# A change to a kernel

A Trainium2 kernel in raw Bass. Each change is traced through the code before it is run; then its result is given, and at the end why.

## The inputs

From the reference program:

~~~python
D_MODEL = 2048
BATCH = 1
SEQ = 256
DEPTH = 2
HEAD_DIM = 128
N_ATTN_HEADS = D_MODEL // (2 * HEAD_DIM)
N_CONV_GROUPS = D_MODEL // (2 * HEAD_DIM)
D_ATTN = N_ATTN_HEADS * HEAD_DIM
D_CONV = N_CONV_GROUPS * HEAD_DIM
D_MIX = D_ATTN + D_CONV
D_IN = 3 * D_ATTN + 3 * D_CONV
SPLIT_POINTS = (D_ATTN, 2 * D_ATTN, 3 * D_ATTN, 3 * D_ATTN + D_CONV, 3 * D_ATTN + 2 * D_CONV)
D_FF = 4 * D_MODEL
CONV_WIDTH = 3
DILATED_CONFIGS = ((128, 1), (512, 4), (2048, 16))
BAND_BLOCK = 128
ROPE_THETA = 10000.0
DEEPNORM_ALPHA = (2 * DEPTH) ** 0.25
DEEPNORM_BETA = (8 * DEPTH) ** -0.25
MOD_SCALE = 0.1
LN_EPS = 1e-5
RMS_EPS = 1e-6
NEG_INF = -1e30
kernel_name = "hymba_dilated_attn_shortconv_deepnorm_adaln"
_drawn_inputs = setup_inputs
def setup_inputs(seed: int = 0) -> dict:
    key = jax.random.key(seed)
    ks = jax.random.split(key, 16)
    f32 = jnp.float32
    col_scale = jnp.ones((D_IN,), f32).at[2 * D_ATTN:3 * D_ATTN].set(DEEPNORM_BETA)
    return {
        "x": jax.random.normal(ks[0], (BATCH, SEQ, D_MODEL), f32),
        "c": jax.random.normal(ks[1], (BATCH, D_MODEL), f32),
        "w_in": jax.random.normal(ks[2], (DEPTH, D_MODEL, D_IN), f32) * (D_MODEL ** -0.5) * col_scale,
        "conv_w": jax.random.normal(ks[3], (DEPTH, CONV_WIDTH, D_CONV), f32) * (CONV_WIDTH ** -0.5),
        "mix_norm_g": 1.0 + 0.02 * jax.random.normal(ks[4], (DEPTH, D_MIX), f32),
        "w_out": jax.random.normal(ks[5], (DEPTH, D_MIX, D_MODEL), f32) * (D_MIX ** -0.5) * DEEPNORM_BETA,
        "w_mod": jax.random.normal(ks[6], (DEPTH, D_MODEL, 6 * D_MODEL), f32) * (D_MODEL ** -0.5) * MOD_SCALE,
        "b_mod": 0.01 * jax.random.normal(ks[7], (DEPTH, 6 * D_MODEL), f32),
        "ln1_g": 1.0 + 0.02 * jax.random.normal(ks[8], (DEPTH, D_MODEL), f32),
        "ln1_b": 0.01 * jax.random.normal(ks[9], (DEPTH, D_MODEL), f32),
        "w_ff1": jax.random.normal(ks[10], (DEPTH, D_MODEL, D_FF), f32) * (D_MODEL ** -0.5) * DEEPNORM_BETA,
        "w_ff2": jax.random.normal(ks[11], (DEPTH, D_FF, D_MODEL), f32) * (D_FF ** -0.5) * DEEPNORM_BETA,
        "ln2_g": 1.0 + 0.02 * jax.random.normal(ks[12], (DEPTH, D_MODEL), f32),
        "ln2_b": 0.01 * jax.random.normal(ks[13], (DEPTH, D_MODEL), f32),
    }
def setup_inputs(seed=0):
    import zlib
    import numpy as np
    out = dict(_drawn_inputs(seed))
    spreads = {}
    factors = {'mix_norm_g': 5.493, 'ln1_b': 3.199, 'ln2_b': 3.284}
    for name, (base, spread) in spreads.items():
        noise = np.random.default_rng([zlib.crc32(name.encode()), seed]).standard_normal(out[name].shape)
        drawn = base * np.exp(spread * noise) if base else spread * noise
        out[name] = __import__('jax').numpy.asarray(drawn.astype(out[name].dtype))
    for name, factor in factors.items():
        out[name] = (out[name] * factor).astype(out[name].dtype)
    return out
~~~

## The kernel

This version passes the check below. Parts that the changes do not touch are left out, as marked.

~~~python
from contextlib import ExitStack
import numpy as np
import concourse.bass as bass
from concourse import mybir
F32 = mybir.dt.float32
F32R = mybir.dt.float32r
ALU = mybir.AluOpType
ACT = mybir.ActivationFunctionType
AX_X = mybir.AxisListType.X
P = 128
D = 2048
SEQ = 256
T = SEQ // P
DEPTH = 2
HEADS = 8
FF = 4 * D
LN_EPS, RMS_EPS, NEG_INF = 1e-5, 1e-6, -1e30
ALPHA = float((2 * DEPTH) ** 0.25)
SCALE = float(P) ** -0.5
KC = D // P
GK = 2
GROUPS = KC // GK
# ... lines 23 to 28 stand in the diff
BLOCKS = FF // D
U_LAYER = U_MIX + 2 * BLOCKS * (D // NCOL)
SLAB = 1024
SC = SLAB // P
# ... lines 33 to 39 stand in the diff
MOD_LAYER = MIX_SLABS + 8
HEAD_AT = [[20 + 24 * g + 2 * h for h in range(4)] for g in range(2)]
Q_AT = [10, 34]
K_AT = [18, 42]
O_AT = [35, 59]
Z_AT = [66, 90]
# ... lines 46 to 53 stand in the diff
        nonlocal n
        at[name] = n
        n += count
    for layer in range(DEPTH):
        modded = layer < DEPTH - 1
        if layer == 0:
            add("start", START_SLABS)
        add(("fill", 2 * layer), 8)
        side = []
        for g in range(2):
            side += [(Q_AT[g], "q", 2, g), (K_AT[g], "k", 2, g), (O_AT[g], "o", 2, g)]
            side += [(HEAD_AT[g][h] + 3, "p", 1, 4 * g + h) for h in range(4)]
            side += [(Z_AT[g], "z", 2, g), (B_AT[g], "b", 2, g), (R_AT[g], "r", 2, g)]
        side += [(p, "red", 1, i) for i, p in enumerate(RED_AT)] + [(GATE_AT, "gate", 4, 0)]
        for _, name, count, i in sorted(side):
            add((name, layer, i), count)
        add(("red", layer, 5), 1)
        add(("fill", 2 * layer + 1), 8)
        add(("loop", layer), 3 * (8 + 2 * modded))
        add(("last h0", layer), 2)
        add(("last gate", layer), 4)
        add(("last h1", layer), 6)
        if modded:
            add(("last red", layer), 2)
    return at
def build(nc, x, cond_c, ln_cols, w_in, w_out, w_ff1, w_ff2, w_mod, b_mod, conv_w, mix_g, ln1_g, ln1_b,
          ln2_g, ln2_b, cos, sin, mask, ident, out):
    JOB = transpose_jobs()
    ctx = ExitStack()
    with ctx:
        def sb(name, shape, dt=F32):
# ... lines 85 to 91 stand in the diff
        u_lo = sb("u_lo", [P, KC, SEQ], F32R)
        m_hi = sb("m_hi", [P, KC, SEQ], F32R)
# ... lines 94 to 100 stand in the diff
        utmp = Z[:, 0:1024].rearrange("p (s n) -> p s n", s=2)
        hid = Z[:, 1024:2048].rearrange("p (t n) -> p t n", t=T)
        lngb = Z[:, 4096:8192].rearrange("p (s a n) -> p s a n", s=4, a=2)
        acc = Z[:, 4096:8192].rearrange("p (t n) -> p t n", t=T)
        S = Z[:, 0:768].rearrange("p (s n) -> p s n", s=2)
        PT = Z[:, 768:1536].rearrange("p (s n) -> p s n", s=2)
        rtmp = Z[:, 1536:2048]
# ... lines 108 to 123 left out
        mod_col = sb("mod_col", [P, SLABS * SC])
        mod_b = sb("mod_b", [P, SLABS * SC])
        mixg = sb("mixg", [P, DEPTH * KC])
        cw = sb("cw", [P, DEPTH * 3 * 8])
        cc_in = sb("cc_in", [P, KC])
        cc_e = sb("cc_e", [P, KC])
        cond = sb("cond", [P, KC])
        lnc = sb("lnc", [P, DEPTH * 4 * KC])
        u_scale = sb("u_scale", [P, KC])
        u_shift = sb("u_shift", [P, KC])
# ... lines 134 to 137 left out
        rst = sb("rst", [P, 8])
        nt = sb("nt", [P, 8])
        nmu = sb("nmu", [P, T])
        mx = sb("mx", [P, 2])
        nmx = sb("nmx", [P, 2, 2])
        rsum = sb("rsum", [P, 8])
        rinv = sb("rinv", [P, 8])
        ssq = sb("ssq", [P, 8])
        banks = [ctx.enter_context(nc.psum_tensor(f"bank{i}", [P, NCOL], F32)) for i in range(8)]
        pacc = [banks[0:2], banks[2:4]]
        tb = banks[4:6]
# ... lines 149 to 157 stand in the diff
        pair_used = sem("pair_used")
        mod_used = sem("mod_used")
        cond_exp = sem("cond_exp")
        cond_ready = sem("cond_ready")
        ones_ready = sem("ones_ready")
        acc_read = [sem(f"acc_read{i}") for i in range(2)]
        t_done = sem("t_done")
        t_read = [sem(f"t_read{i}") for i in range(2)]
        split_hi = sem("split_hi")
        split_ready = sem("split_ready")
        s_done = sem("s_done")
        s_read = sem("s_read")
        o_done = sem("o_done")
        o_read = sem("o_read")
        max_ready = sem("max_ready")
        exp_ready = sem("exp_ready")
        rope_ready = sem("rope_ready")
        rinv_ready = sem("rinv_ready")
        o_ready = sem("o_ready")
        var_ready = sem("var_ready")
        sd_ready = sem("sd_ready")
        sq_ready = sem("sq_ready")
# ... lines 180 to 185 stand in the diff
        act_step = sem("act_step")
        dve_step = sem("dve_step")
        stored = sem("stored")
        block = ctx.enter_context(nc.Block())
        def norm_index(fill):
            return 6 * ((fill - 1) // 2) + (4 if fill % 2 else 5)
        def at(b, per, const):
            return const if b is None else b * per + const
        def wait_job(eng, n):
            eng.wait_ge(t_done, n + 1)
        @block.sync
        def _(sp):
            small = [(idn[:], ident), (cs[:], cos), (sn[:], sin), (msk[:], mask), (mod_b[:], b_mod),
                     (mixg[:], mix_g), (cw[:], conv_w), (cc_in[:], cond_c), (lnc[:], ln_cols)]
            for dst, src in small:
                sp.dma_start(dst, src).then_inc(small_in, 16)
# ... lines 202 to 216 stand in the diff
                        load(w_in, (u + layer * U_IN) * GROUPS + j, u + base, j)
                with sp.Fori(0, U_OUT) as u:
                    for j in range(GROUPS):
                        load(w_out, (u + layer * U_OUT) * GROUPS + j, u + (base + U_IN), j)
                with sp.Fori(0, BLOCKS) as b:
                    for half, weights in enumerate((w_ff1, w_ff2)):
                        for u in range(4):
                            for j in range(GROUPS):
                                load(weights, (b * 4 + (layer * 4 * BLOCKS + u)) * GROUPS + j,
                                     b * 8 + (base + U_MIX + 4 * half + u), j)
            for s in range(4):
                sp.wait_ge(x_ready, 4 * (2 * DEPTH - 1) + s + 1)
                sp.dma_start(out.rearrange("(t p) n -> p t n", p=P)[:, :, s * NCOL:(s + 1) * NCOL],
                             xt[:, :, s * NCOL:(s + 1) * NCOL]).then_inc(stored, 16)
            sp.wait_ge(stored, 16 * 4)
        @block.gpsimd
        def _(pool):
            def chunk(row):
                return w_mod[bass.ds(row, 1), :, :].rearrange("a p n -> p a n")
            for k in range(8):
                pool.dma_start(start_raw[:, k:k + 1, :], chunk(k)).then_inc(start_in[k], 16)
            with pool.Fori(1, 2 * START_SLABS) as r:
                for k in range(8):
# ... lines 240 to 251 stand in the diff
            def sync(ins):
                ins.then_inc(act_step, 1)
# ... lines 254 to 263 stand in the diff
                wait_job(act, job)
                if affine is None:
                    act.wait_ge(split_ready, n - 1)
                    nc.scalar.activation(utmp[:, slot, :], tb[bank][:], ACT.Copy).then_inc(t_read[bank], 1)
                else:
                    if not (isinstance(n, int) and n < 2):
                        act.wait_ge(split_ready, n - 1)
                    for c in range(2):
                        scale, bias = affine(chunk + c)
                        ins = nc.scalar.activation(utmp[:, slot, c * SEQ:(c + 1) * SEQ],
                                                   tb[bank][:, c * SEQ:(c + 1) * SEQ], ACT.Identity,
                                                   bias=bias, scale=scale)
                    ins.then_inc(t_read[bank], 1)
            def split_high(read, slot, bank, dst, chunk):
                act.wait_ge(t_read[bank], read)
                nc.scalar.activation(dst[:, chunk:chunk + 2, :], utmp[:, slot, :], ACT.Copy).then_inc(split_hi, 1)
# ... lines 280 to 285 left out
            def load_gb(fill):
                g, b = (ln1_g, ln1_b) if fill % 2 else (ln2_g, ln2_b)
                layer = (fill - 1) // 2
                for s in range(4):
                    for a, src in enumerate((g, b)):
                        act.dma_start(lngb[:, s, a, :], src[layer:layer + 1, s * NCOL:(s + 1) * NCOL]
                                      .to_broadcast([P, NCOL])).then_inc(gb_in[s], 16)
# ... lines 293 to 302 stand in the diff
            def fill_unit(fill, unit, side):
                if fill:
                    deviation(norm_index(fill))
                    normalise(fill, 0)
                    normalise(fill, 1)
                if fill == 0:
                    act.wait_ge(norm_ready, 1)
                fill_job(fill, 0)
                fill_job(fill, 1)
                if fill:
                    normalise(fill, 2)
                fill_job(fill, 2)
                fill_job(fill, 3)
                for j in range(GROUPS):
                    ahead(unit, j)
                    if j == 0 and fill:
                        normalise(fill, 3)
# ... lines 320 to 323 left out
            def relu_square(b, u0):
                par = u0 % 2
                act.wait_ge(pair_used, at(b, 64, 8 * u0 + 8))
                for t in range(T):
                    ins = nc.scalar.activation(hid[:, t, :], pacc[par][t][:], ACT.Relu)
                ins.then_inc(acc_read[par], 1)
                act.wait_ge(acc_read[par], at(b, 4, u0 // 2 + 1))
                nc.scalar.activation(hid[:], hid[:], ACT.Square).then_inc(hid_ready, 1)
            def mixer(layer):
                base = U_LAYER * layer
                def side(u, j):
                    p = 8 * u + j
                    for g in range(2):
                        for name, at, dst in (("q", Q_AT[g], QT), ("k", K_AT[g], KT)):
                            if p == at:
                                for i in range(2):
                                    job = JOB[(name, layer, g)] + i
                                    wait_job(act, job)
                                    nc.scalar.activation(dst[:, 2 * i:2 * i + 2, :], tb[job % 2][:],
                                                         ACT.Copy).then_inc(t_read[job % 2], 1)
                        if p == 8 * (3 * g + 2) + 7:
                            act.wait_ge(pair_used, 8 * (base + u + 1))
                            for t in range(T):
                                ins = nc.scalar.activation(V[:, t, :], pacc[u % 2][t][:], ACT.Copy)
                            ins.then_inc(acc_read[u % 2], 1)
                        for h in range(4):
                            head = 8 * layer + 4 * g + h
                            start = HEAD_AT[g][h]
                            if p == start + 1:
                                act.wait_ge(max_ready, head + 1)
                                for t in range(T):
                                    sl = S[:, h % 2, t * P:(1 + 2 * t) * P]
                                    ins = nc.scalar.activation(sl, sl, ACT.Exp, bias=nmx[:, h % 2, t:t + 1],
                                                               accum_out=rsum[:, 4 * t + h:4 * t + h + 1])
                                ins.then_inc(exp_ready, 1)
                            if p == start + 3:
                                job = JOB[("p", layer, 4 * g + h)]
                                wait_job(act, job)
                                nc.scalar.activation(PT[:, h % 2, :], tb[job % 2][:, 0:3 * P],
                                                     ACT.Copy).then_inc(t_read[job % 2], 1)
                            if p == start + 5:
                                act.wait_ge(o_done, 10 * layer + 4 * g + h + 1)
                                act.wait_ge(rinv_ready, head + 1)
                                for t in range(T):
                                    nc.scalar.activation(junk[:, t, :], obank[:, t * P:(t + 1) * P], ACT.Square,
                                                         scale=rinv[:, 4 * t + h:4 * t + h + 1],
                                                         accum_out=ssq[:, 4 * t + h:4 * t + h + 1])
                                nc.scalar.activation(O[:, :, h * P:(h + 1) * P],
                                                     obank[:, 0:T * P].rearrange("p (t n) -> p t n", t=T),
                                                     ACT.Copy).then_inc(o_read, 1)
                        if p == HEAD_AT[g][3] + 6:
                            deviation(6 * layer + g)
                        if p == O_AT[g]:
                            for i in range(2):
                                job = JOB[("o", layer, g)] + i
                                n = SPLITS * layer + 8 + 2 * g + i
                                col = KC * layer
# ... lines 381 to 383 left out
                        if p == 8 * (3 * g + 6) + 7:
                            act.wait_ge(pair_used, 8 * (base + u + 1))
                            for t in range(T):
                                ins = nc.scalar.activation(A[:, t, :], pacc[u % 2][t][:], ACT.Copy)
                            ins.then_inc(acc_read[u % 2], 1)
                        if p == Z_AT[g]:
                            for i in range(2):
                                job = JOB[("z", layer, g)] + i
                                wait_job(act, job)
                                nc.scalar.activation(ZT[:, 2 * i:2 * i + 2, 2:2 + SEQ],
                                                     tb[job % 2][:].rearrange("p (c n) -> p c n", c=2),
                                                     ACT.Copy).then_inc(t_read[job % 2], 1)
                        if p == 8 * (3 * g + 8) + 7:
                            act.wait_ge(pair_used, 8 * (base + u + 1))
                            for t in range(T):
                                ins = nc.scalar.activation(B[:, t, :], pacc[u % 2][t][:], ACT.Copy)
                            ins.then_inc(acc_read[u % 2], 1)
                        if p == B_AT[g]:
# ... lines 402 to 407 left out
                        if p == R_AT[g]:
                            for i in range(2):
# ... lines 410 to 412 left out
                                nc.scalar.activation(m_hi[:, c:c + 2, :], Y[:, 2 * i:2 * i + 2, :],
                                                     ACT.Copy).then_inc(split_hi, 1)
                    if p == GATE_AT:
# ... lines 416 to 419 left out
                for u in range(U_MIX):
                    if u == 0:
                        fill_unit(2 * layer, base, lambda j: side(0, j))
                    else:
                        for j in range(GROUPS):
                            ahead(base + u, j)
                            side(u, j)
            def gate_rows(job0):
                for i in range(4):
                    job = job0 + i
                    wait_job(act, job)
                    nc.scalar.activation(gate[:, i * NCOL:(i + 1) * NCOL], tb[job % 2][:],
                                         ACT.Identity, bias=1.0).then_inc(t_read[job % 2], 1)
            def hidden(layer, b, s, block_no, job0):
                per = 8 + 2 * (layer < DEPTH - 1)
# ... lines 435 to 439 left out
            def mlp(layer):
                base = U_LAYER * layer + U_MIX
                def after_up(j):
                    if j == 7:
                        relu_square(None, base)
                        act.wait_ge(x_ready, 4 * (2 * layer + 1))
                        for t in range(T):
                            nc.scalar.activation(acc[:, t, :], zero[:].to_broadcast([P, D]),
                                                 ACT.Copy).then_inc(acc_zero, 1)
                fill_unit(2 * layer + 1, base, after_up)
                with act.Fori(0, BLOCKS - 1) as b:
                    for v in range(8):
                        for j in range(GROUPS):
                            ahead(b * 8 + (base + 1 + v), j)
                            if v < 4 and j == 2:
                                hidden(layer, b, v, 0, JOB[("loop", layer)] + LOOP_H[v])
# ... lines 456 to 458 left out
                final = layer == DEPTH - 1
                for v in range(7):
                    for j in range(GROUPS):
                        if not (final and v == 6 and j + AHEAD >= GROUPS):
# ... lines 463 to 475 left out
            nc.scalar.activation(cc_e[:], cc_in[:], ACT.Exp, scale=-1.0).then_inc(cond_exp, 1)
            nc.scalar.activation(nsn[:], sn[:], ACT.Copy, scale=-1.0).then_inc(cond_exp, 1)
            for j in range(AHEAD):
                prepare(0, j, first=True)
            for layer in range(DEPTH):
                mixer(layer)
                mlp(layer)
            fill = 2 * DEPTH
            deviation(norm_index(fill))
            for s in range(4):
                normalise(fill, s)
        @block.vector
        def _(dve):
            step = [0]
            def sync(ins):
                ins.then_inc(dve_step, 1)
                step[0] += 1
# ... lines 493 to 499 stand in the diff
            def mod_step(n, k, par, src, arrived, count):
                dve.wait_ge(arrived, count[1])
                a = mod_acc[:, par, :]
                if k == 0:
                    ins = nc.vector.tensor_scalar(a, src, cond[:, 0:1], None, ALU.mult)
                else:
                    dve.wait_ge(mod_used, count[0])
                    ins = nc.vector.scalar_tensor_tensor(out=a, in0=src, scalar=cond[:, k:k + 1], in1=a,
                                                         op0=ALU.mult, op1=ALU.add)
                ins.then_inc(mod_used, 1)
            def mod_next(q, loop=None):
# ... lines 511 to 520 stand in the diff
                    cols = slice(n * SC, (n + 1) * SC)
                    o, b = mod_col[:, cols], mod_b[:, cols]
                else:
                    o, b = mod_col[:, bass.ds(loop_n, SC)], mod_b[:, bass.ds(loop_n, SC)]
                nc.vector.tensor_tensor(o, tb[bank][:, 0:SC], b, ALU.add).then_inc(t_read[bank], 1)
            def split_low(n, src, hi, lo, chunk):
                dve.wait_ge(split_hi, n + 1)
                nc.vector.tensor_tensor(lo[:, chunk:chunk + 2, :], src, hi[:, chunk:chunk + 2, :].bitcast(F32),
                                        ALU.subtract).then_inc(split_ready, 1)
            def utmp_pair(slot):
                return utmp[:, slot, :].rearrange("p (c n) -> p c n", c=2)
# ... lines 532 to 534 left out
            def root(n, width):
                dve.wait_ge(sd_ready, n + 1)
                w = slice(0, width)
                sync(nc.vector.reciprocal(rst[:, w], sd[:, w]))
                sync(nc.vector.tensor_tensor(nt[:, w], rst[:, w], rst[:, w], ALU.mult))
                sync(nc.vector.scalar_tensor_tensor(out=nt[:, w], in0=nt[:, w], scalar=-0.5, in1=ve[:, w],
                                                    op0=ALU.mult, op1=ALU.mult))
                return nc.vector.scalar_tensor_tensor(out=rst[:, w], in0=nt[:, w], scalar=1.5, in1=rst[:, w],
                                                      op0=ALU.add, op1=ALU.mult)
            def statistics(fill, slab=None):
# ... lines 545 to 547 left out
                nc.vector.tensor_scalar(ve[:, 0:T], mv[:, :, 1], LN_EPS, None, ALU.add).then_inc(var_ready, 1)
# ... lines 549 to 551 left out
                if fill < 2 * DEPTH:
                    modulation(fill)
                sync(root(norm_index(fill), T))
                nc.vector.scalar_tensor_tensor(out=nmu[:], in0=mv[:, :, 0], scalar=-1.0, in1=rst[:, 0:T],
                                               op0=ALU.mult, op1=ALU.mult).then_inc(norm_ready, 1)
            def modulation(fill):
                shift = (6 * (fill // 2) + 3 * (fill % 2)) * KC
                sh, scale = mod_col[:, shift:shift + KC], mod_col[:, shift + KC:shift + 2 * KC]
                if fill == 0:
                    nc.vector.tensor_scalar(u_scale[:], scale, 1.0, None, ALU.add)
                    return nc.vector.tensor_copy(u_shift[:], sh)
                col = (4 * ((fill - 1) // 2) + 2 * ((fill - 1) % 2)) * KC
                g, b = lnc[:, col:col + KC], lnc[:, col + KC:col + 2 * KC]
                nc.vector.scalar_tensor_tensor(out=u_scale[:], in0=scale, scalar=1.0, in1=g, op0=ALU.add, op1=ALU.mult)
# ... lines 566 to 576 stand in the diff
                sync(ins)
                for t in range(T):
                    ins = nc.vector.tensor_tensor(xt[:, t, sl], xt[:, t, sl], lngb[:, s, 1, :], ALU.add)
                ins.then_inc(x_ready, 1)
# ... lines 581 to 586 stand in the diff
                    ahead(unit, j)
                    if j in (1, 4):
                        fill_low(fill, 4 if j == 1 else 6)
                        fill_low(fill, 5 if j == 1 else 7)
                    if fill and j in (2, 3, 5, 6):
                        gain(fill, (2, 3, 5, 6).index(j))
                    side(j)
            def residual(unit, par, s, alpha):
                dve.wait_ge(pair_used, 8 * unit + 8)
                sl = slice(s * NCOL, (s + 1) * NCOL)
                for t in range(T):
                    pr = pacc[par][t]
                    ins = nc.vector.tensor_tensor(pr[:], pr[:], gate[:, sl], ALU.mult)
                sync(ins)
                for t in range(T):
                    ins = nc.vector.scalar_tensor_tensor(out=xt[:, t, sl], in0=xt[:, t, sl], scalar=alpha,
                                                         in1=pacc[par][t][:], op0=ALU.mult, op1=ALU.add)
                ins.then_inc(acc_read[par], 1)
                dve.wait_ge(acc_read[par], unit // 2 + 1)
                for t in range(T):
                    ins = nc.vector.bn_stats(stats[:, t, s, :], xt[:, t, sl])
                sync(ins)
            def mixer(layer):
# ... lines 610 to 618 stand in the diff
                            job = JOB[("red", layer, i)]
                            reduced(n, job, job % 2)
                    for g in range(2):
                        for which in range(2):
                            if p == 8 * (3 * g + which) + 7:
                                rotate(u)
                        for h in range(4):
                            head = 8 * layer + 4 * g + h
                            start = HEAD_AT[g][h]
# ... lines 628 to 634 left out
                        if p == HEAD_AT[g][3] + 5:
                            dve.wait_ge(o_read, 8 * layer + 4 * g + 4)
                            nc.vector.tensor_scalar(ve[:], ssq[:], 1.0 / P, RMS_EPS, ALU.mult,
                                                    ALU.add).then_inc(var_ready, 1)
                        if p == HEAD_AT[g][3] + 6:
                            sync(root(6 * layer + g, 8))
                            sync(nc.vector.tensor_tensor(rst[:], rst[:], rinv[:], ALU.mult))
                            o8 = Z[:, 7176:8200].rearrange("p (i n) -> p i n", n=P)
                            nc.vector.tensor_tensor(o8, o8, rst[:].rearrange("p (i o) -> p i o", o=1).to_broadcast([P, 8, P]),
                                                    ALU.mult).then_inc(o_ready, 1)
                        if p == O_AT[g]:
# ... lines 646 to 648 left out
                        if p == 8 * (3 * g + 7) + 7:
                            dve.wait_ge(pair_used, 8 * (base + u + 1))
                            dve.wait_ge(acc_read[(u - 1) % 2], (base + u - 1) // 2 + 1)
                            for t in range(T):
                                ins = nc.vector.tensor_tensor(A[:, t, :], pacc[u % 2][t][:], A[:, t, :], ALU.mult)
                            ins.then_inc(acc_read[u % 2], 1)
                            sync(nc.vector.memset(ZT[:, :, 0:2], 0.0))
                        if p == Z_AT[g] + 1:
                            convolve(layer, g)
                        if p == B_AT[g]:
                            for i in range(2):
                                job = JOB[("b", layer, g)] + i
                                wait_job(dve, job)
                                nc.vector.tensor_tensor(Y[:, 2 * i:2 * i + 2, :],
                                                        tb[job % 2][:].rearrange("p (c n) -> p c n", c=2),
                                                        Y[:, 2 * i:2 * i + 2, :], ALU.mult).then_inc(t_read[job % 2], 1)
                        if p == SSQ_AT[g]:
                            dve.wait_ge(o_done, 10 * layer + 8 + g + 1)
                            nc.vector.tensor_scalar(ve[:], obank[:, 0:8], 1.0 / P, RMS_EPS, ALU.mult,
                                                    ALU.add).then_inc(var_ready, 1)
                            root(6 * layer + 2 + g, 8).then_inc(rms_ready, 1)
                        if p == R_AT[g]:
                            for i in range(2):
                                job = JOB[("r", layer, g)] + i
                                wait_job(dve, job)
                                for c in range(2):
                                    col = KC * layer + 8 + 4 * g + 2 * i + c
                                    yc = Y[:, 2 * i + c, :]
                                    ins = nc.vector.scalar_tensor_tensor(
                                        out=yc, in0=tb[job % 2][:, c * SEQ:(c + 1) * SEQ],
                                        scalar=mixg[:, col:col + 1], in1=yc, op0=ALU.mult, op1=ALU.mult)
# ... lines 680 to 689 left out
                def rotate(u):
                    dve.wait_ge(pair_used, 8 * (base + u + 1))
                    for t in range(T):
# ... lines 693 to 697 left out
                        for a in range(2):
                            nc.vector.tensor_tensor(o[:, :, a, :], ps[:, :, a, :], rows(cs), ALU.mult)
                        nc.vector.tensor_tensor(r[:, :, 0, :], ps[:, :, 1, :], rows(nsn), ALU.mult)
                        ins = nc.vector.tensor_tensor(r[:, :, 1, :], ps[:, :, 0, :], rows(sn), ALU.mult)
# ... lines 702 to 706 left out
                        ins = nc.vector.tensor_tensor(A[:, t, :], A[:, t, :], rtmp, ALU.add)
# ... lines 708 to 711 left out
                def scores(head, h):
                    s = S[:, h % 2, :]
                    dve.wait_ge(s_done, head + 1)
                    nc.vector.scalar_tensor_tensor(out=s, in0=sbank[:, 0:3 * P], scalar=SCALE, in1=msk[:],
                                                   op0=ALU.mult, op1=ALU.add).then_inc(s_read, 1)
# ... lines 717 to 719 left out
                    nc.vector.tensor_scalar(nmx[:, h % 2, :], mx[:], -1.0, None, ALU.mult).then_inc(max_ready, 1)
                def convolve(layer, g):
# ... lines 722 to 724 left out
                    for tap in range(3):
                        for c in range(4):
                            col = (layer * 3 + tap) * 8 + 4 * g + c
                            w, src = cw[:, col:col + 1], ZT[:, c, tap:tap + SEQ]
                            if tap == 0:
                                ins = nc.vector.tensor_scalar(Y[:, c, :], src, w, None, ALU.mult)
                            else:
                                ins = nc.vector.scalar_tensor_tensor(out=Y[:, c, :], in0=src, scalar=w,
                                                                     in1=Y[:, c, :], op0=ALU.mult, op1=ALU.add)
                        sync(ins)
                for u in range(U_MIX):
                    if u == 0:
                        slab = (START_SLABS + layer * MOD_LAYER - 1, JOB[("last red", layer - 1)] + 1) if layer else None
                        fill_unit(2 * layer, base, lambda j: side(0, j), slab)
                    else:
                        for j in range(GROUPS):
                            ahead(base + u, j)
                            side(u, j)
            def mlp(layer):
                base = U_LAYER * layer + U_MIX
                modded = layer < DEPTH - 1
                stride = 8 + 2 * modded
                q0 = (layer * MOD_LAYER + MIX_SLABS) * KC
                slab0 = START_SLABS + layer * MOD_LAYER + MIX_SLABS
                fill_unit(2 * layer + 1, base, lambda j: None,
                          (START_SLABS + layer * MOD_LAYER + 5, JOB[("red", layer, 5)]))
                loop0 = JOB[("loop", layer)]
                with dve.Fori(0, BLOCKS - 1) as b:
                    q = 0
                    for v in range(8):
                        unit = b * 8 + (base + 1 + v)
                        for j in range(GROUPS):
                            ahead(unit, j)
                            if modded and j in FF_MOD_AT:
                                mod_next(q0 + q, loop=b)
# ... lines 760 to 768 left out
                        if 3 <= v < 7:
                            par = (v + 1) % 2
                            s = v - 3
                            sl = slice(s * NCOL, (s + 1) * NCOL)
                            dve.wait_ge(pair_used, 8 * unit + 8)
                            if v == 3:
                                dve.wait_ge(acc_zero, T * (layer + 1))
                            for t in range(T):
                                ins = nc.vector.tensor_tensor(acc[:, t, sl], pacc[par][t][:], acc[:, t, sl], ALU.add)
                            ins.then_inc(acc_read[par], 1)
                last = base + 8 * (BLOCKS - 1) + 1
                final = layer == DEPTH - 1
                q = q0 + 32 * (BLOCKS - 1)
                for v in range(7):
                    for j in range(GROUPS):
                        if not (final and v == 6 and j + AHEAD >= GROUPS):
                            ahead(last + v, j)
                        if modded and (j in FF_MOD_AT or (v < 4 and j == 7)):
                            mod_next(q)
# ... lines 788 to 800 left out
            def fold(layer, s):
                job = JOB[("last gate", layer)] + s
                dve.wait_ge(t_read[job % 2], job // 2 + 1)
                sl = slice(s * NCOL, (s + 1) * NCOL)
                par = s % 2
                if s == 0:
                    u = U_LAYER * layer + U_MIX + 8 * (BLOCKS - 1)
                    dve.wait_ge(acc_read[(u - 1) % 2], (u - 1) // 2 + 1)
                for t in range(T):
                    ins = nc.vector.tensor_tensor(acc[:, t, sl], acc[:, t, sl], gate[:, sl], ALU.mult)
                sync(ins)
                for t in range(T):
                    ins = nc.vector.scalar_tensor_tensor(out=xt[:, t, sl], in0=xt[:, t, sl], scalar=ALPHA,
                                                         in1=acc[:, t, sl], op0=ALU.mult, op1=ALU.add)
# ... lines 815 to 820 left out
            sync(nc.vector.tensor_scalar(cc_e[:], cc_e[:], 1.0, None, ALU.add))
            sync(nc.vector.reciprocal(cc_e[:], cc_e[:]))
            nc.vector.tensor_tensor(cond[:], cc_in[:], cc_e[:], ALU.mult).then_inc(cond_ready, 1)
            dve.wait_ge(cond_ready, 1)
            for n in range(START_SLABS):
# ... lines 826 to 828 left out
                for k in range(KC):
                    q = n * KC + k
                    mod_step(n, k, n % 2, start_raw[:, q % 8, :], start_in[q % 8], (q, 16 * (q // 8 + 1)))
            for n in range(START_SLABS - 2, START_SLABS):
                job = JOB["start"] + n
                reduced(n, job, job % 2)
            for b in range(2):
                dve.wait_ge(t_read[b], START_SLABS // 2)
            modulation(0).then_inc(norm_ready, 1)
            for j in range(AHEAD):
                prepare(0, j)
            for layer in range(DEPTH):
# ... lines 841 to 847 stand in the diff
            def begin_job(job, bank=None, reads=None):
                bank = job % 2 if bank is None else bank
                if reads is None:
                    reads = job // 2
                    if reads < 1:
                        return tb[bank]
                pe.wait_ge(t_read[bank], reads)
                return tb[bank]
            def unit_groups(b, u0, hi, lo, operand=None, side=None):
                par = u0 % 2
                unit = at(b, 8, u0)
                for j in range(GROUPS):
                    if j == 0 and u0 >= 2:
                        pe.wait_ge(acc_read[par], at(b, 4, u0 // 2))
                    if operand is not None:
                        pe.wait_ge(split_ready, operand + (j + 1))
                    pe.wait_ge(lo_ready, 8 * unit + (j + 1))
                    for kk in range(GK):
                        k = GK * j + kk
                        wh = w_hi[:, j % AHEAD, kk * NCOL:(kk + 1) * NCOL]
                        wl = w_lo[:, j % AHEAD, kk * NCOL:(kk + 1) * NCOL]
                        for t in range(T):
                            o = pacc[par][t][:]
# ... lines 871 to 873 left out
                            ins = nc.tensor.matmul(o, hi[:, k, tok], wl, start=False, stop=(k == KC - 1))
# ... lines 875 to 877 left out
            def reduce_slab(par, job, bank=None, reads=None, steps=None):
                b = begin_job(job, bank, reads)
                pe.wait_ge(mod_used, steps)
                for c in range(SC):
                    ins = nc.tensor.matmul(b[:, c:c + 1], mod_acc[:, par, c * P:(c + 1) * P], ones[:, 0:1],
                                           start=True, stop=True)
                ins.then_inc(t_done, 1)
            def gate_rows(part, job0, after):
                pe.wait_ge(t_read[after % 2], after // 2 + 1)
                for i in range(4):
                    b = begin_job(job0 + i)
                    for c in range(4):
                        col = part * KC + 4 * i + c
                        ins = nc.tensor.matmul(b[:, c * P:(c + 1) * P], mod_col[:, col:col + 1].to_broadcast([P, P]),
                                               idn[:], start=True, stop=True)
                    ins.then_inc(t_done, 1)
            def turn(job, src, bank=None, reads=None):
                b = begin_job(job, bank, reads)
                for c in range(2):
                    for t in range(T):
                        ins = nc.tensor.transpose(b[:, c * SEQ + t * P:c * SEQ + (t + 1) * P], src(c, t), idn[:])
# ... lines 899 to 905 stand in the diff
                         lambda c, t: xt[:, t, (c0 + c) * P:(c0 + c + 1) * P])
            def fill_unit(fill, unit, side):
                fill_slice(fill, 0)
                fill_slice(fill, 1)
                def both(j):
                    if j in (1, 3):
                        fill_slice(fill, 2 if j == 1 else 3)
                    side(j)
                unit_groups(None, unit, u_hi, u_lo, operand=fill // 2 * SPLITS + fill % 2 * 16, side=both)
            def mixer(layer):
                base = U_LAYER * layer
                def side(u, j):
                    p = 8 * u + j
                    if p == GATE_AT:
                        gate_rows(6 * layer + 2, JOB[("gate", layer, 0)],
                                  JOB[("red", layer, 1)] if layer == 0 else JOB[("last red", layer - 1)] + 1)
                    for i, at in enumerate(RED_AT):
                        if p == at:
                            done = (START_SLABS + layer * MOD_LAYER + i + 1) * KC
                            reduce_slab(i % 2, JOB[("red", layer, i)], steps=done)
                    for g in range(2):
                        if p in (Q_AT[g], K_AT[g]):
                            name, which = ("q", 0) if p == Q_AT[g] else ("k", 1)
# ... lines 929 to 932 left out
                        for h in range(4):
                            head = 8 * layer + 4 * g + h
                            start = HEAD_AT[g][h]
# ... lines 936 to 968 left out
                        if p == O_AT[g]:
# ... lines 970 to 973 left out
                        if p == Z_AT[g]:
# ... lines 975 to 979 left out
                        if p == B_AT[g]:
# ... lines 981 to 997 left out
                        if p == R_AT[g]:
                            pe.wait_ge(rms_ready, 2 * layer + g + 1)
                            for i in range(2):
                                b = begin_job(JOB[("r", layer, g)] + i)
                                for c in range(2):
                                    for t in range(T):
                                        idx = 4 * t + 2 * i + c
                                        ins = nc.tensor.matmul(b[:, c * SEQ + t * P:c * SEQ + (t + 1) * P],
                                                               rst[:, idx:idx + 1].to_broadcast([P, P]), idn[:],
                                                               start=True, stop=True)
                                ins.then_inc(t_done, 1)
                for u in range(U_MIX):
# ... lines 1010 to 1016 left out
                reduce_slab(1, JOB[("red", layer, 5)],
                            steps=(START_SLABS + layer * MOD_LAYER + 6) * KC)
            def mlp(layer):
                base = U_LAYER * layer + U_MIX
                modded = layer < DEPTH - 1
                stride = 8 + 2 * modded
                steps0 = (START_SLABS + layer * MOD_LAYER + MIX_SLABS) * KC
# ... lines 1024 to 1031 left out
                loop0 = JOB[("loop", layer)]
                with pe.Fori(0, BLOCKS - 1) as b:
                    for v in range(8):
                        def side(j, v=v):
# ... lines 1036 to 1039 left out
                            if modded and (v, j) in ((4, 1), (7, 7)):
                                off = 8 + (v == 7)
                                reduce_slab(int(v == 7), b * stride + (loop0 + off), bank=(loop0 + off) % 2,
                                            reads=b * (stride // 2) + (loop0 + off) // 2,
                                            steps=b * 32 + (steps0 + KC * (1 + (v == 7))))
# ... lines 1045 to 1086 left out
def kernel(x, c, w_in, conv_w, mix_norm_g, w_out, w_mod, b_mod, ln1_g, ln1_b, w_ff1, w_ff2, ln2_g, ln2_b):
# ... lines 1088 to 1090 left out
    w_in = np.asarray(w_in)
    order = [0, 2, 4, 1, 3, 5, 8, 10, 6, 9, 11, 7]
    w_in = np.concatenate([w_in[:, :, s * NCOL:(s + 1) * NCOL] for s in order], axis=2)
# ... lines 1094 to 1098 left out
        "w_in": _groups(w_in),
# ... lines 1100 to 1120 left out
~~~

## The check

Each version is built for the chip and then run in the instruction-level simulator with its race detector on. The run must end, and the outputs must be finite and agree with the reference within bounds. A version can fail by a data race, a semaphore race, a deadlock, NaN or inf, wrong values, a read of memory that it has not written, or a refusal by the build. The simulator fills memory that was never written with NaN and refuses most reads of bytes that still belong to an earlier tile.

## Change 1, to the kernel above

~~~diff
--- before.py
+++ after.py
@@ -23,6 +23,8 @@
 NCOL = 512
 GW = GK * NCOL
 AHEAD = 4
+RAW = 4
+MODS = 4
 U_IN = (6 * D // 2) // NCOL
 U_OUT = D // NCOL
 U_MIX = U_IN + U_OUT
@@ -33,7 +35,7 @@
 SLABS = DEPTH * 6 * D // SLAB
 START_SLABS = 2 * D // SLAB
 MIX_SLABS = 6
-MIX_MOD_AT = (0, 1, 2, 4, 5, 6)
+MIX_MOD_AT = [8 * u + j for u in range(1, 16) for j in range(7) if j != 3 or u >= 9]
 FF_MOD_AT = (1, 3, 4, 6)
 SPLITS = 56
 LOOP_H = (0, 2, 4, 6)
@@ -46,8 +48,12 @@
 B_AT = [72, 96]
 SSQ_AT = [74, 98]
 R_AT = [76, 100]
-RED_AT = [22, 43, 65, 86, 107]
 GATE_AT = 54
+TAKEN = {Q_AT[g] for g in range(2)} | {K_AT[g] for g in range(2)} | {O_AT[g] for g in range(2)} \
+    | {HEAD_AT[g][h] + 3 for g in range(2) for h in range(4)} \
+    | {Z_AT[g] for g in range(2)} | {B_AT[g] for g in range(2)} | {R_AT[g] for g in range(2)} | {GATE_AT}
+RED_AT = [min(p for p in range(MIX_MOD_AT[KC * (i + 1) - 1] + 2, 8 * U_MIX) if p not in TAKEN)
+          for i in range(MIX_SLABS - 1)]
 def transpose_jobs():
     at, n = {}, 0
     def add(name, count):
@@ -85,7 +91,7 @@
             return ctx.enter_context(nc.sbuf_tensor(name, shape, dt))
         def sem(name):
             return ctx.enter_context(nc.semaphore(name))
-        raw = sb("raw", [P, GROUPS, GW])
+        raw = sb("raw", [P, RAW, GW])
         w_hi = sb("w_hi", [P, AHEAD, GW], F32R)
         w_lo = sb("w_lo", [P, AHEAD, GW], F32R)
         u_hi = sb("u_hi", [P, KC, SEQ], F32R)
@@ -94,7 +100,7 @@
         m_lo = sb("m_lo", [P, KC, SEQ], F32R)
         xt = sb("xt", [P, T, D])
         gate = sb("gate", [P, D])
-        mod_raw = sb("mod_raw", [P, 2, SLAB])
+        mod_raw = sb("mod_raw", [P, MODS, SLAB])
         mod_acc = sb("mod_acc", [P, 2, SLAB])
         Z = sb("Z", [P, 8200])
         start_raw = Z[:, 0:8 * SLAB].rearrange("p (s n) -> p s n", n=SLAB)
@@ -149,9 +155,9 @@
         sbank, obank = banks[6], banks[7]
         small_in = sem("small_in")
         x_in = sem("x_in")
-        raw_in = [sem(f"raw_in{j}") for j in range(GROUPS)]
+        raw_in = [sem(f"raw_in{j}") for j in range(RAW)]
         start_in = [sem(f"start_in{j}") for j in range(8)]
-        mod_in = [sem(f"mod_in{j}") for j in range(2)]
+        mod_in = [sem(f"mod_in{j}") for j in range(MODS)]
         gb_in = [sem(f"gb_in{j}") for j in range(4)]
         hi_ready = sem("hi_ready")
         lo_ready = sem("lo_ready")
@@ -180,6 +186,7 @@
         rms_ready = sem("rms_ready")
         norm_ready = sem("norm_ready")
         xhat_ready = sem("xhat_ready")
+        xhat1_ready = sem("xhat1_ready")
         x_ready = sem("x_ready")
         hid_ready = sem("hid_ready")
         acc_zero = sem("acc_zero")
@@ -202,15 +209,16 @@
             sp.dma_start(xt[:], x.rearrange("(t p) n -> p t n", p=P)).then_inc(x_in, 16)
             sp.wait_ge(mod_used, 44)
             def load(weights, row, unit, j, free=True):
+                slot = j % RAW
                 if free:
-                    sp.wait_ge(lo_ready, 8 * (unit - 1) + j + 1)
-                sp.dma_start(raw[:, j:j + 1, :],
-                             weights[bass.ds(row, 1), :, :].rearrange("a p n -> p a n")).then_inc(raw_in[j], 16)
+                    sp.wait_ge(lo_ready, 8 * unit + (j - RAW + 1))
+                sp.dma_start(raw[:, slot:slot + 1, :],
+                             weights[bass.ds(row, 1), :, :].rearrange("a p n -> p a n")).then_inc(raw_in[slot], 16)
             for layer in range(DEPTH):
                 base = U_LAYER * layer
                 if layer == 0:
                     for j in range(GROUPS):
-                        load(w_in, j, 0, j, free=False)
+                        load(w_in, j, 0, j, free=j >= RAW)
                 first = 1 if layer == 0 else 0
                 with sp.Fori(first, U_IN) as u:
                     for j in range(GROUPS):
@@ -240,12 +248,12 @@
                     pool.wait_ge(mod_used, 8 * r + (k - 7))
                     pool.dma_start(start_raw[:, k:k + 1, :], chunk(r * 8 + k)).then_inc(start_in[k], 16)
             first = START_SLABS * KC
-            for k in range(2):
+            for k in range(MODS):
                 pool.dma_start(mod_raw[:, k:k + 1, :], chunk(first + k)).then_inc(mod_in[k], 16)
-            with pool.Fori(1, (SLABS - START_SLABS) * KC // 2) as r:
-                for k in range(2):
-                    pool.wait_ge(mod_used, 2 * r + (first + k - 1))
-                    pool.dma_start(mod_raw[:, k:k + 1, :], chunk(r * 2 + (first + k))).then_inc(mod_in[k], 16)
+            with pool.Fori(1, (SLABS - START_SLABS) * KC // MODS) as r:
+                for k in range(MODS):
+                    pool.wait_ge(mod_used, MODS * r + (first + k - MODS + 1))
+                    pool.dma_start(mod_raw[:, k:k + 1, :], chunk(r * MODS + (first + k))).then_inc(mod_in[k], 16)
         @block.scalar
         def _(act):
             step = [0]
@@ -254,10 +262,10 @@
                 step[0] += 1
                 act.wait_ge(act_step, step[0])
             def prepare(unit, j, first=False):
-                act.wait_ge(raw_in[j], 16 * (unit + 1))
+                act.wait_ge(raw_in[j % RAW], unit * (16 * GROUPS // RAW) + 16 * (j // RAW + 1))
                 if not first:
                     act.wait_ge(pair_used, 8 * unit + (j - AHEAD + 1))
-                nc.scalar.activation(w_hi[:, j % AHEAD, :], raw[:, j, :], ACT.Copy).then_inc(hi_ready, 1)
+                nc.scalar.activation(w_hi[:, j % AHEAD, :], raw[:, j % RAW, :], ACT.Copy).then_inc(hi_ready, 1)
             def ahead(unit, j):
                 prepare(unit + (j + AHEAD) // GROUPS, (j + AHEAD) % GROUPS)
             def split(n, slot, job, bank, dst, chunk, affine=None):
@@ -293,10 +301,8 @@
             def normalise(fill, s):
                 if s == 0:
                     act.wait_ge(norm_ready, fill + 1)
-                for t in range(T):
-                    sl = xt[:, t, s * NCOL:(s + 1) * NCOL]
-                    nc.scalar.activation(sl, sl, ACT.Identity, bias=nmu[:, t:t + 1],
-                                         scale=rst[:, t:t + 1]).then_inc(xhat_ready, 1)
+                sl = xt[:, 0, s * NCOL:(s + 1) * NCOL]
+                nc.scalar.activation(sl, sl, ACT.Identity, bias=nmu[:, 0:1], scale=rst[:, 0:1]).then_inc(xhat_ready, 1)
             def deviation(n):
                 act.wait_ge(var_ready, n + 1)
                 nc.scalar.activation(sd[:], ve[:], ACT.Sqrt).then_inc(sd_ready, 1)
@@ -493,7 +499,7 @@
                 dve.wait_ge(dve_step, step[0])
             def prepare(unit, j):
                 dve.wait_ge(hi_ready, 8 * unit + (j + 1))
-                nc.vector.tensor_tensor(w_lo[:, j % AHEAD, :], raw[:, j, :], w_hi[:, j % AHEAD, :].bitcast(F32),
+                nc.vector.tensor_tensor(w_lo[:, j % AHEAD, :], raw[:, j % RAW, :], w_hi[:, j % AHEAD, :].bitcast(F32),
                                         ALU.subtract).then_inc(lo_ready, 1)
             def ahead(unit, j):
                 prepare(unit + (j + AHEAD) // GROUPS, (j + AHEAD) % GROUPS)
@@ -511,10 +517,10 @@
                 k, par = q % KC, q // KC % 2
                 first = START_SLABS * KC
                 if loop is None:
-                    count = (first + q, 16 * (q // 2 + 1))
+                    count = (first + q, 16 * (q // MODS + 1))
                 else:
-                    count = (loop * 32 + (first + q), loop * 256 + 16 * (q // 2 + 1))
-                mod_step(None, k, par, mod_raw[:, q % 2, :], mod_in[q % 2], count)
+                    count = (loop * 32 + (first + q), loop * (16 * 32 // MODS) + 16 * (q // MODS + 1))
+                mod_step(None, k, par, mod_raw[:, q % MODS, :], mod_in[q % MODS], count)
             def reduced(n, job, bank, loop_n=None):
                 wait_job(dve, job)
                 if loop_n is None:
@@ -566,11 +572,15 @@
                 sync(nc.vector.scalar_tensor_tensor(out=u_shift[:], in0=scale, scalar=1.0, in1=b,
                                                     op0=ALU.add, op1=ALU.mult))
                 sync(nc.vector.tensor_tensor(u_shift[:], u_shift[:], sh, ALU.add))
+            def normalise(s):
+                sl = xt[:, 1, s * NCOL:(s + 1) * NCOL]
+                nc.vector.tensor_scalar(sl, sl, rst[:, 1:2], nmu[:, 1:2], ALU.mult, ALU.add).then_inc(xhat1_ready, 1)
             def gain(fill, s):
                 dve.wait_ge(gb_in[s], 32 * fill)
                 if fill < 2 * DEPTH:
                     wait_job(dve, JOB[("fill", fill)] + 2 * s + 1)
-                dve.wait_ge(xhat_ready, 8 * (fill - 1) + 2 * (s + 1))
+                dve.wait_ge(xhat_ready, 4 * (fill - 1) + s + 1)
+                dve.wait_ge(xhat1_ready, 4 * (fill - 1) + s + 1)
                 sl = slice(s * NCOL, (s + 1) * NCOL)
                 for t in range(T):
                     ins = nc.vector.tensor_tensor(xt[:, t, sl], xt[:, t, sl], lngb[:, s, 0, :], ALU.mult)
@@ -581,6 +591,9 @@
             def fill_unit(fill, unit, side, slab=None):
                 if fill:
                     statistics(fill, slab)
+                    dve.wait_ge(norm_ready, fill + 1)
+                    for s in range(4):
+                        normalise(s)
                 for i in range(4):
                     fill_low(fill, i)
                 for j in range(GROUPS):
@@ -610,9 +623,8 @@
                 base = U_LAYER * layer
                 def side(u, j):
                     p = 8 * u + j
-                    if j in MIX_MOD_AT:
-                        q = 6 * u + MIX_MOD_AT.index(j)
-                        mod_next(q + (layer * MOD_LAYER * KC))
+                    if p in MIX_MOD_AT:
+                        mod_next(MIX_MOD_AT.index(p) + layer * MOD_LAYER * KC)
                     for i, at in enumerate(RED_AT):
                         if p == at:
                             n = START_SLABS + layer * MOD_LAYER + i
@@ -841,7 +853,9 @@
                 mixer(layer)
                 mlp(layer)
             statistics(2 * DEPTH)
+            dve.wait_ge(norm_ready, 2 * DEPTH + 1)
             for s in range(4):
+                normalise(s)
                 gain(2 * DEPTH, s)
         @block.tensor
         def _(pe):
@@ -899,7 +913,8 @@
                 ins.then_inc(t_done, 1)
             def fill_slice(fill, s):
                 if fill:
-                    pe.wait_ge(xhat_ready, 8 * (fill - 1) + 2 * (s + 1))
+                    pe.wait_ge(xhat_ready, 4 * (fill - 1) + s + 1)
+                    pe.wait_ge(xhat1_ready, 4 * (fill - 1) + s + 1)
                 for i in range(2):
                     c0 = 4 * s + 2 * i
                     turn(JOB[("fill", fill)] + 2 * s + i,
~~~

### Trace

1. Hunks in order.
- Constants: `RAW = 4`, `MODS = 4`; `MIX_MOD_AT` becomes a list of positions p = 8u+j; `RED_AT` is derived from it, avoiding `TAKEN`.
- Buffers: `raw` goes from 8 slots to 4, `mod_raw` from 2 to 4.
- Semaphores: `raw_in` has 4, `mod_in` has 4, `xhat1_ready` is new.
- SP `load`: slot `j % RAW`, new wait on `lo_ready`.
- Pool: `mod_raw` loop by MODS, new wait on `mod_used`.
- ACT: `prepare` slot and count; `normalise` covers only t=0.
- DVE: `prepare` slot; `mod_next` counts; new `normalise` for t=1; `gain` waits; `fill_unit` and the tail call it; mixer `side` uses `p in MIX_MOD_AT`.
- PE: `fill_slice` waits on both xhat semaphores.

2. Raw ring. GROUPS = 8, so a unit uses each slot twice. `sp.wait_ge(lo_ready, 8 * unit + (j - RAW + 1))`: at unit 0, j=4 the wait is 1, meaning chunk 0 has been through DVE. At unit 1, j=0 it is 5, meaning chunk 4, the last user of slot 0. At unit 95, j=7 it is 764, meaning chunk 763. ACT waits `unit * 32 + 16 * (j // RAW + 1)`: unit 0 j=4 gives 32 on `raw_in[0]`, and unit 1 j=0 gives 48. The DVE subtraction waits `hi_ready`, so `lo_ready` covers both readers. Each slot's next DMA follows a wait on its last one, so two DMAs never share a semaphore in flight. The startup loads with `free=j >= RAW` wait for 1 to 4, which the four startup `prepare` calls supply. Closed by the new `lo_ready` wait.

3. Space. `raw` loses 16 KiB per partition, `mod_raw` gains 8 KiB. The total falls.

4. Normalisation split. DVE waits `norm_ready >= fill + 1`, which its own `statistics` raises after `rst` and `nmu`. Then four `tensor_scalar` calls act on `xt[:, 1, ...]`, with fp32 `[P,1]` pointer scalars `rst[:, 1:2]` and `nmu[:, 1:2]`. These are legal operands and share a dtype. ACT works on `xt[:, 0, ...]`, which is disjoint. ACT adds 4 to `xhat_ready` per fill, DVE adds 4 to `xhat1_ready`. The waits `4 * (fill - 1) + s + 1` run 1 to 4 at fill 1 and 13 to 16 at fill 4. `gain` waits for both, and for the PE transposes through `JOB[("fill", fill)] + 2 * s + 1`. Does DVE wait on something behind itself? The new normalise calls come before `fill_low` and `gain`, and `norm_ready` is raised earlier in DVE's own stream. Closed.

5. Pool ring by itself. first = 4·16 = 64 and the chunks are (24−4)·16 = 320, local q = 0..319. The load of q = 4r+k waits `mod_used >= 4r + 64 + k - 3`, which is 64 + (q−4) + 1, the completion of step q−4. For example q=4 waits 65. This is right provided that `mod_used` equals 64 plus the number of distinct steps done. `count` gives 16·(q//4+1); in the loop each trip adds 128 for 8 loads per slot. Closed on that proviso.

6. How many entries has `MIX_MOD_AT`? It is `[8*u+j for u in range(1, 16) for j in range(7) if j != 3 or u >= 9]`. Units 1..8 give 6 each, 48. Units 9..15 are 7 units of 7, giving 49. The total is 97. The mixer needs MIX_SLABS·KC = 96. The old tuple had 6 entries for each of 16 units, 96. Does every entry fire? DVE's mixer runs `side(u, j)` for all u up to 15 and j up to 7, and index 96 sits at u=15, j=6, p=126. `if p in MIX_MOD_AT: mod_next(MIX_MOD_AT.index(p) + layer * MOD_LAYER * KC)` has no bound, so `mod_next(96)` runs in layer 0. The 97th entry is a real extra step.

7. Is chunk 96 then skipped by the MLP? `q0 = (layer * MOD_LAYER + MIX_SLABS) * KC` = 96 for layer 0, the loop has `q = 0`, and its first call is `mod_next(q0 + q, loop=b)`, so chunk 96 is processed again on trip b=0. The proviso of step 5 is broken from here.

8. Follow layer 0. At p=126: wait `mod_in[0] >= 16*(24+1) = 400`, k=0, par = 6%2 = 0, write `mod_acc[:, 0, :]`, and `mod_used` becomes 64+97 = 161. Slab 4, the last user of par 0, is reduced at `RED_AT[4]`: index 79 is u=13, j=3, p=107, and 107+2 = 109 is free. So that overwrite is safe. But Pool's load of chunk 100 into slot 0 waits 4·25+64−3 = 161, which is now met. Pool issues that DMA into `mod_raw[:, 0, :]`. In the MLP, `mod_next(96, loop=b)` waits only `mod_in[0] >= 400`, already reached by chunk 96, and reads `mod_raw[:, 0, :]`. No wait on 416, chunk 100's arrival, stands before it. The DMA write and the DVE read of slot 0 are unordered, and if the DMA lands first the data is chunk 100 instead of 96.

9. Does another wait order them? The intervening DVE waits concern, among others, `hi_ready`, `pair_used`, `acc_read`, `sd_ready`, `norm_ready`, `split_hi`, `xhat`, `gb_in` and transposes; none depends on chunk 100's increment. The race is not closed.

10. The offset persists. The k=1 step of q=97 waits `mod_used >= 64+97 = 161`, already met before the repeated k=0 step, which raises 162. So the read of `mod_acc` is not ordered behind that write by its own semaphore; the Trainium skill warns in its VectorE page that the DRAIN does not make a same-engine read-after-write safe. Chunk 101 is issued at 162, before step 97 has consumed slot 1, so two DMAs may share `mod_in[1]`; that is a semaphore hazard as well, but later.

11. Layer 1: index 96 gives q = 96+224 = 320, beyond 319. It waits `mod_in[0] >= 16*(80+1) = 1296`, while that slot gets 80 loads, 1280. DVE would stop there for ever, but this is a whole layer later than step 8.

12. `RED_AT`: index 15 is p=28, giving 30; index 31 is p=49, where 51 is taken, giving 52; index 47 is p=70, where 72 is taken, giving 73; index 63 is p=89, giving 91; then 109. `GATE_AT` 54 follows red 1 at 52. Jobs are sorted by p, and p is unique. Each slab's reduction precedes the k=0 step of the slab two later. Closed.

13. Weighing. The rings, the normalise split and the reduction positions hold. The 97-entry list breaks the count. The first consequence is the unordered refill of `mod_raw` slot 0 against the repeated read in layer 0; the impossible wait of 1296 follows only in layer 1. Under a race detector the forecast is a data race, with a hang behind it if the run went on.

Verdict before the run: it fails with a data race (chance of passing: 3 in 100).

### Result

The version failed with a data race.

~~~text
RaceCondition: Single-core race (core 0)
READ(mod_raw) without proper synchronization with prior op WRITE(mod_raw) that updates mod_in0 to 416, but this READ only waited on mod_in0 >= 400. The prior op is SDMA packets on SWDGE queue 0 (qPoolDynamic) engines 0,1,2,3,4,5,6,7,8,9,10,11,12,13,14,15 (#164 on engine 0).
Prior Instruction I-1511 :  PL DMACopy out=[dt.float32@mod_raw_set:[[4096, 128], [1, 1024]], R64[Pool_bcreg0_lo:Pool_bcreg0_hi]] in=[dt.float32@w_mod_dram_set:R[Pool_tmp_1509][[1024, 128], [1, 1024]], R64[Pool_bcreg0_lo:Pool_bcreg0_hi]] queue=qPoolDynamic mode=Copy oob_is_err=True cce_op=AluOpType.bypass single_packet=False ant_dge_precooked=False  update:S[mod_in0]+=16
Current Instruction I-5683 : DVE TensorScalarPtr wait:S[mod_in0]>=R[DVE_tmp_5680] out=[dt.float32@mod_acc_set:[[2048, 128], [1, 1024]]] in=[dt.float32@mod_raw_set:[[4096, 128], [1, 1024]], dt.float32@cond_set:[[16, 128], [1, 1]]] op0=AluOpType.mult reverse0=False op1=AluOpType.bypass reverse1=False apply_transpose=False is_tensor_scalar_addr=False is_scalar_tensor_tensor=False is_tensor_tensor_scan=False negate_second_output=False  update:S[mod_used]++1
~~~

## Trying a fix

Steps 6 to 8 found this fault: the 97th entry of `MIX_MOD_AT` releases chunk 100, the Pool write taking `mod_in0` to 416, while the repeated chunk 96 in the MLP waits only for 400. The list must hold `MIX_SLABS * KC` positions, which also removes step 11's wait.

~~~diff
--- before.py
+++ after.py
@@ -36,5 +36,5 @@
 START_SLABS = 2 * D // SLAB
 MIX_SLABS = 6
-MIX_MOD_AT = [8 * u + j for u in range(1, 16) for j in range(7) if j != 3 or u >= 9]
+MIX_MOD_AT = [8 * u + j for u in range(1, 16) for j in range(7) if j != 3 or u >= 9][:MIX_SLABS * KC]
 FF_MOD_AT = (1, 3, 4, 6)
 SPLITS = 56
~~~

With 96 entries, layer 0 makes 96 mixer and 128 MLP steps, and layer 1 makes 96: exactly the 320 chunks loaded. Each chunk then has one consumer, and `mod_used` matches Pool's waits. The last entry is p=125; `RED_AT` reads indices only to 79, so it stays put. No buffer grows. The remaining risk is a second fault in the raw ring or the normalisation split that the early race hid, though both hold when recounted. Chance of passing: 90 in 100.

The patched version passed the check.

The run confirms that 96 entries remove the race, and no second fault showed; the patched version was not run on a chip. The slice cures the fault: each chunk has one consumer again, and no wait is added. It gives up only the position p=126, which owned no chunk. The rings and the normalisation split stay, but no run tested either alone.

## Why change 1 failed

A slot may be refilled only after its last reader. The rule comes from the code: `mod_used` counts steps, and Pool reads that count as chunks consumed, which holds only while each chunk is read once. Before the change `q = 6 * u + MIX_MOD_AT.index(j)` over 16 units stopped at 95, so the MLP's `q0` began at a fresh chunk. On a chip the DMA could overwrite the slot before or during the read.

The trace in hindsight. The forecast was right. Steps 6 to 8 decided it.

Step 10's "two DMAs may share `mod_in[1]`" follows from the printed waits, though it was not run: Pool issues chunk 101 at 162, which the repeated step 96 raises, and only step 97 waits for chunk 97's arrival, with 400 on `mod_in[1]`.

Step 11's hang was not run; the patched version lacks it, since index 96 is gone. Steps 9 and 12 rested partly on left-out lines.

To carry over. When a schedule of consumer steps is rewritten, count its entries against the number of chunks that its phase owns, because one extra step both frees a ring slot early and leaves the next phase waiting on a value already reached.
